# A change to a kernel

A Trainium2 kernel in raw Bass. Each change is traced through the code before it is run; then its result is given, and at the end why.

## The inputs

From the reference program:

~~~python
D_MODEL = 1024
BATCH = 1
SEQ = 128
DEPTH = 2
DEC_BATCH = 1
DEC_SEQ = 1024
PAST_LEN = 128
GRID_W = 64
MIXER_ORDER = ('rglru', 'pool')
N_MIXERS = len(MIXER_ORDER)
D_RNN = D_MODEL
N_LRU_BLOCKS = 4
LRU_BLOCK = D_RNN // N_LRU_BLOCKS
CONV_W = 4
CONV_LEFT = 2
LRU_C = 8.0
POOL_WINDOWS = (2, 4, 8, 16)
N_POOL_GROUPS = len(POOL_WINDOWS)
POOL_GROUP = D_MODEL // N_POOL_GROUPS
D_FF = -(-8 * D_MODEL // (3 * 256)) * 256
N_MOD = 6
EPS = 1e-6
POS_THETA = 10000.0
kernel_name = 'hybrid_rglru_pool_diffusion_step'
_drawn_inputs = setup_inputs
def setup_inputs(seed: int = 0) -> dict:
    key = jax.random.key(seed)
    ks = iter(jax.random.split(key, 48))
    d = D_MODEL
    def nrm(shape, scale):
        return jax.random.normal(next(ks), shape, jnp.float32) * scale
    def gain(shape):
        return 1.0 + nrm(shape, 0.05)
    def lru_lambda():
        u = jax.random.uniform(next(ks), (2, D_RNN), jnp.float32, 0.9, 0.999)
        a0 = u ** (1.0 / LRU_C)
        return jnp.log(a0) - jnp.log1p(-a0)
    inp = {}
    inp['x_prompt'] = nrm((BATCH, SEQ, d), 1.0)
    inp['x_sample'] = nrm((DEC_BATCH, DEC_SEQ, d), 1.0)
    inp['state_l0_rglru'] = nrm((DEC_BATCH, 2, D_RNN), 0.5)
    inp['c'] = nrm((DEC_BATCH, d), 1.0)
    inp['c_ctx'] = nrm((d,), 1.0)
    inp['l0_mod_w'] = nrm((d, N_MOD * d), 0.5 * d ** -0.5)
    inp['l0_mod_b'] = nrm((N_MOD * d,), 0.01)
    inp['l0_mix_pre_g'] = gain((d,))
    inp['l0_mix_post_g'] = gain((d,))
    inp['l0_w_in'] = nrm((d, 2 * D_RNN), d ** -0.5)
    inp['l0_conv_w'] = nrm((CONV_W, D_RNN), CONV_W ** -0.5)
    inp['l0_conv_b'] = nrm((D_RNN,), 0.01)
    inp['l0_gate_a_w'] = nrm((2, N_LRU_BLOCKS, LRU_BLOCK, LRU_BLOCK), LRU_BLOCK ** -0.5)
    inp['l0_gate_a_b'] = nrm((2, D_RNN), 0.01)
    inp['l0_gate_x_w'] = nrm((2, N_LRU_BLOCKS, LRU_BLOCK, LRU_BLOCK), LRU_BLOCK ** -0.5)
    inp['l0_gate_x_b'] = nrm((2, D_RNN), 0.01)
    inp['l0_lambda'] = lru_lambda()
    inp['l0_w_out'] = nrm((D_RNN, d), D_RNN ** -0.5)
    inp['l0_ffn_pre_g'] = gain((d,))
    inp['l0_ffn_post_g'] = gain((d,))
    inp['l0_ffn_w_in'] = nrm((d, 2 * D_FF), d ** -0.5)
    inp['l0_ffn_w_out'] = nrm((D_FF, d), D_FF ** -0.5)
    inp['l1_mod_w'] = nrm((d, N_MOD * d), 0.5 * d ** -0.5)
    inp['l1_mod_b'] = nrm((N_MOD * d,), 0.01)
    inp['l1_mix_pre_g'] = gain((d,))
    inp['l1_mix_post_g'] = gain((d,))
    inp['l1_pool_w'] = nrm((N_POOL_GROUPS, POOL_GROUP, POOL_GROUP), POOL_GROUP ** -0.5)
    inp['l1_pool_b'] = nrm((d,), 0.01)
    inp['l1_pool_scale'] = gain((d,))
    inp['l1_ffn_pre_g'] = gain((d,))
    inp['l1_ffn_post_g'] = gain((d,))
    inp['l1_ffn_w_in'] = nrm((d, 2 * D_FF), d ** -0.5)
    inp['l1_ffn_w_out'] = nrm((D_FF, d), D_FF ** -0.5)
    return inp
def setup_inputs(seed=0):
    import zlib
    import numpy as np
    out = dict(_drawn_inputs(seed))
    spreads = {}
    factors = {'state_l0_rglru': 8.0,
     'l0_mix_post_g': 4.17,
     'l0_gate_a_b': 36.849,
     'l0_gate_x_b': 8.0,
     'l0_ffn_pre_g': 3.031,
     'l0_ffn_post_g': 3.997,
     'l1_mod_b': 4.097,
     'l1_mix_pre_g': 4.377,
     'l1_mix_post_g': 4.257,
     'l1_pool_b': 35.158,
     'l1_pool_scale': 3.825,
     'l1_ffn_pre_g': 3.297,
     'l1_ffn_post_g': 4.248}
    for name, (base, spread) in spreads.items():
        noise = np.random.default_rng([zlib.crc32(name.encode()), seed]).standard_normal(out[name].shape)
        drawn = base * np.exp(spread * noise) if base else spread * noise
        out[name] = __import__('jax').numpy.asarray(drawn.astype(out[name].dtype))
    for name, factor in factors.items():
        out[name] = (out[name] * factor).astype(out[name].dtype)
    return out
~~~

## The kernel

This version passes the check below. Parts that the changes do not touch are left out, as marked.

~~~python
from contextlib import ExitStack
import numpy as np
import concourse.bass as bass
from concourse import mybir
F32 = mybir.dt.float32
F32R = mybir.dt.float32r
ALU = mybir.AluOpType
ACT = mybir.ActivationFunctionType
P = 128
D = 1024
KT = D // P
CTX = 128
LAT = 1024
T = CTX + LAT
NG = 3
GT = T // NG
DFF = 2816
HB = 2
NB = DFF // (HB * P)
# ... lines 20 to 70 left out
def landed_values():
    count, out = [0, 0], []
# ... lines 73 to 83 left out
O_XIN = 0
O_WOUT = O_XIN + 2 * T // P
O_FFN = [O_WOUT + 24, 0]
O_POOL = O_FFN[0] + 24 * NB
O_FFN[1] = O_POOL + 24
O_LAST = [start + 24 * (NB - 1) for start in O_FFN]
PAIRS = [0, 6 * NB]
# ... lines 91 to 100 left out
def program(nc, a, scratch_x, scratch_h, consts, outs):
    ctx = ExitStack()
    at = [(nc.sbuf_base + 31) // 32 * 32]
    def place(name, shape, dt, offset):
        return nc.alloc_sbuf_tensor_at(name, shape, dt, offset=offset)
# ... lines 106 to 116 left out
    mv_hi = place("mv_hi", [P, KT, T], F32R, r_hi)
    mv_lo = place("mv_lo", [P, KT, T], F32R, r_lo)
    x_old = place("x_old", [P, KT, T], F32, r_hi)
    wide = place("wide", [P, KT, T], F32, r_lo)
# ... lines 121 to 128 left out
    r_z = region(7 * T * 4)
    lru_a = place("lru_a", [P, 2, T], F32, r_z)
    lru_i = place("lru_i", [P, 2, T], F32, r_z + 2 * T * 4)
    lru_m = place("lru_m", [P, 2, T], F32, r_z + 4 * T * 4)
    lru_f = place("lru_f", [P, T], F32, r_z + 6 * T * 4)
    h_sum = place("h_sum", [P, 6, T], F32, r_z)
    hid_hi = place("hid_hi", [P, HB, T], F32R, r_z)
# ... lines 136 to 141 stand in the diff
    pool_d = place("pool_d", [P, 3, PL], F32, r_z)
    pool_g = place("pool_g", [P, 3, PL], F32, r_z + 3 * PL * 4)
    pos = place("pos", [P, NPOS], F32, r_z + 4 * D * 4)
    states_t = place("states_t", [16, P], F32, r_z + 6 * T * 4)
    acc = place("acc", [P, GT], F32, r_z + 7 * T * 4 - 2 * GT * 4)
    diag = place("diag", [P, GT], F32, r_z + 7 * T * 4 - GT * 4)
# ... lines 148 to 151 left out
    modv = place("modv", [P, 2, 48, 2], F32, region(2 * 96 * 4))
    coef = place("coef", [P, 2, 4, KT, 2], F32, region(2 * 4 * KT * 2 * 4))
# ... lines 154 to 159 left out
    with ctx:
        bank = [ctx.enter_context(nc.psum_tensor(f"bank{i}", [P, 512], F32)) for i in range(8)]
        NORM_BANK, MOD_BANK, T_BANKS = 6, 7, (4, 5, 7)
# ... lines 163 to 183 left out
        out_ready = sem("out_ready")
        out_taken = sem("out_taken")
        squares = sem("squares")
# ... lines 187 to 191 left out
        rstd_used = sem("rstd_used")
        t_ready, t_freed = sem("t_ready"), sem("t_freed")
        rstd_ready = sem("rstd_ready")
        x_new = sem("x_new")
        affine_ready = sem("affine_ready")
        mv_hi_done = sem("mv_hi_done")
        mv_ready = sem("mv_ready")
        x_stored = [sem(f"x_stored{g}") for g in range(NG)]
        x_loaded = [sem(f"x_loaded{g}") for g in range(NG)]
# ... lines 201 to 208 left out
        mixed_ready = sem("mixed_ready")
        gate_ready = sem("gate_ready")
        pair_ready = sem("pair_ready")
# ... lines 212 to 225 left out
        def group(t, g):
            return t[:, :, g * GT:(g + 1) * GT]
        def segments(g):
            return [(0, CTX, CTX_C), (CTX, GT, LAT_C)] if g == 0 else [(g * GT, (g + 1) * GT, LAT_C)]
        def released(w):
# ... lines 231 to 237 left out
            if item[0] == "pool":
                return out_ready, O_POOL + 24
            if item[0] in ("gate", "up"):
                return pair_ready, PAIRS[item[1]] + 6 * (item[2] + 1)
            return out_ready, O_FFN[item[1]] + 24 * (item[2] + 1)
        def slot(w):
            return w % 3
        def done_count(m):
# ... lines 246 to 251 stand in the diff
        @block.sync
        def _(sp):
# ... lines 254 to 335 left out
        def _(pe):
# ... lines 337 to 348 left out
            def as_split(n):
                def wait(part):
                    return lambda: pe.wait_ge(mv_ready, 4 * n + part + 1)
                return {2 * part: [wait(part)] for part in range(4)}
# ... lines 353 to 381 left out
            def norm_sum():
                n = sums[0]
                pe.wait_ge(acc_ready, n + 1)
                if n:
                    pe.wait_ge(rstd_used, n)
                for c in range(GT // P):
                    last = pe.matmul(bank[NORM_BANK][:, c:c + 1], acc[:, c * P:(c + 1) * P], ones[:, 0:1],
                                     start=True, stop=True)
                last.then_inc(sum_ready, 1)
                sums[0] += 1
            spreads = [0]
            def norm_spread():
                n = spreads[0]
                pe.wait_ge(diag_ready, n + 1)
                pe.matmul(bank[NORM_BANK][:, P:P + GT], ones[:, :], diag[:, :], start=True, stop=True
                          ).then_inc(spread_ready, 1)
                spreads[0] += 1
            def norm_both():
                norm_sum()
                norm_spread()
            def out_bank(n, i=None, per=0):
                free = bank_free(n)
                if free > 0:
                    pe.wait_ge(out_taken, free if i is None else i * per + free)
                return bank[out_bank_of(n)]
            def turn_x(t):
                pe.wait_ge(x_landed[t], 16)
                for half in range(2):
# ... lines 410 to 413 left out
                    last.then_inc(out_ready, 1)
# ... lines 415 to 437 left out
            pe.wait_ge(out_taken, O_WOUT)
            folds = {("branch", 2, 1): 8, ("branch", 2, 2): 9,
                     ("branch", 3, 0): 10, ("branch", 3, 1): 11, ("branch", 3, 2): 12}
            for item in MIX_PHASES:
# ... lines 442 to 459 left out
                for g in range(NG):
                    if (kind, n, g) in folds:
                        mod_fold(folds[kind, n, g])
                    for j in range(2):
                        if p >= 4:
                            pe.wait_ge(p_freed, p - 3)
                        product(bank[p % 4][:, 0:GT], columns(slot(w), j), moving_of(mv_hi, mv_lo, g), range(KT),
                                as_split(g) if item == ("rec", 0) and j == 0 else {}).then_inc(p_ready, 1)
                        p += 1
                if item == ("branch", 3):
                    pe.wait_ge(states_ready, 1)
                    pe.transpose(bank[NORM_BANK][0:16, 0:P], states[:, :], ident).then_inc(states_turned, 1)
# ... lines 472 to 480 stand in the diff
                        w = WEIGHT["w_out", m // 2]
                        pe.wait_ge(w_ready, w + 1)
                        product(out_bank(n)[:, 0:GT], columns(slot(w), m % 2), moving_of(mv_hi, mv_lo, g), range(KT),
                                as_split(NG + g) if (c, m) == (0, 0) else norms_at.get((c, g, m), {})
                                ).then_inc(out_ready, 1)
                        n += 1
                        done = n - O_WOUT
                        if done % 2 == 0 and 13 + done // 2 - 1 < 20:
                            mod_fold(13 + done // 2 - 1)
            def ffn_in(layer, b, g, j, i=None, gate_norms={}, up_norms={}):
                k = PAIRS[layer] + 6 * b + 2 * g + j
                wg, wu = WEIGHT["gate", layer, b], WEIGHT["up", layer, b]
                def at_round(v, per):
                    return v if i is None else i * per + v
                if g == 0 and j == 0:
                    pe.wait_ge(w_ready, at_round(wg + 1, 6))
                if k >= 2:
                    pe.wait_ge(silu_done, at_round(k - 1, 12))
                product(bank[2 * (k % 2)][:, 0:GT], columns(slot(wg), j), moving_of(mv_hi, mv_lo, g), range(KT),
                        gate_norms).then_inc(gate_ready, 1)
                if g == 0 and j == 0:
                    pe.wait_ge(w_ready, at_round(wu + 1, 6))
                if k >= 2:
                    pe.wait_ge(hid_ready, at_round(k - 1, 12))
                product(bank[2 * (k % 2) + 1][:, 0:GT], columns(slot(wu), j), moving_of(mv_hi, mv_lo, g), range(KT),
                        up_norms).then_inc(pair_ready, 1)
            def ffn_out(layer, b, g, m, i=None):
                n = O_FFN[layer] + 24 * b + KT * g + m
                wd = WEIGHT["down", layer, b]
                def at_round(v, per):
                    return v if i is None else i * per + v
                if m == 0:
                    if g == 0:
                        pe.wait_ge(w_ready, at_round(wd + 1, 6))
                    pe.wait_ge(hid_split, at_round(PAIRS[layer] + 6 * b + 2 * g + 2, 12))
                product(out_bank(n, i, 48)[:, 0:GT], columns(slot(wd), m, kt=HB), moving_of(hid_hi, hid_lo, g),
                        range(HB)).then_inc(out_ready, 1)
            def ffn_block(layer, b, i=None):
                m0, count = block_mods(layer, b)
                for g in range(NG):
                    for j in range(HB):
                        ffn_in(layer, b, g, j, i)
                        nth = 2 * g + j - 3
                        if 0 <= nth < count:
                            mod_fold(m0 + nth, i)
# ... lines 526 to 539 stand in the diff
                    for m in range(KT):
                        ffn_out(layer, 0, g, m)
                    if layer == 0 and g < 2:
                        mod_fold(20 + g)
            def ffn_rest(layer):
                with pe.Fori(0, LOOPS) as i:
# ... lines 546 to 574 stand in the diff
            pe.wait_ge(pool_ready_d, len(POOL_D))
            pe.wait_ge(pool_ready_g, len(POOL_G))
            def pool_out(g, m):
                gi, j = m // 2, m % 2
                product(out_bank(O_POOL + KT * g + m)[:, 0:GT],
                        lambda k: [t[:, slot(w), (gi * 2 + k) * 2 * P + j * P:(gi * 2 + k) * 2 * P + (j + 1) * P]
# ... lines 581 to 592 stand in the diff
                    ffn_in(1, NB - 1, g, j)
            pe.wait_ge(hid_split, PAIRS[1] + 6 * NB)
            def turn_y(g):
                pe.wait_ge(x_new, KT * (3 * NG + g + 1))
# ... lines 597 to 617 left out
        def _(act):
# ... lines 619 to 638 left out
            def split_hi(w, i=None):
# ... lines 640 to 643 left out
                if w >= 3:
                    s, v = released(w - 3)
                    act.wait_ge(s, v if i is None else i * (12 if s is pair_ready else 48) + v)
                elif w == 0:
# ... lines 648 to 657 stand in the diff
                act.activation(var[:, :], var[:, :], ACT.Sqrt).then_inc(rstd_ready, 1)
                stats[0] += 1
            affines = [0]
            def norm_hi(g):
                for part in range(4):
                    affines[0] += 1
                    act.wait_ge(affine_ready, affines[0])
# ... lines 665 to 681 stand in the diff
            act.wait_ge(out_ready, O_WOUT)
            for g in range(NG):
                norm_hi(g)
            def evacuate(item):
# ... lines 686 to 695 left out
                for g in range(NG):
# ... lines 697 to 699 left out
                    for j in range(2):
# ... lines 701 to 709 left out
                        else:
                            c0 = LP + g * GT - CTX
                            act.activation(rec[:, j, c0:c0 + GT], src[:, 0:GT], ACT.Copy).then_inc(p_freed, 1)
# ... lines 713 to 717 left out
            def gates(n):
                p = P_START["gates", n]
                for j in range(2):
                    for d in range(2):
# ... lines 722 to 727 left out
                        for dst, bias in ((lru_a, V_BA), (lru_i, V_BX)):
                            for g in range(NG):
                                act.wait_ge(p_ready, p + 1)
                                act.activation(dst[:, d, g * GT:(g + 1) * GT], bank[p % 4][:, 0:GT], ACT.Sigmoid,
                                               bias=vec[:, bias + col:bias + col + 1]).then_inc(p_freed, 1)
# ... lines 733 to 753 left out
            for g in range(NG):
                for t0, t1 in ((0, 2), (2, 8)):
                    act.wait_ge(mixed_ready, t1)
                    s0 = MIXED_AT[t0]
                    act.activation(group(mv_hi, g)[:, t0:t1], group(mixed, g)[:, s0:s0 + t1 - t0], ACT.Copy
                                   ).then_inc(mv_hi_done, 1)
# ... lines 760 to 762 left out
            def ffn_evacuate(layer, b, g, i=None, js=range(HB)):
                def at_round(v, per):
                    return v if i is None else i * per + v
                for j in js:
                    k = PAIRS[layer] + 6 * b + 2 * g + j
                    act.wait_ge(gate_ready, at_round(k + 1, 12))
                    if k >= 2:
                        act.wait_ge(hid_split, at_round(k - 1, 12))
                    act.activation(hid[:, k % 2, :], bank[2 * (k % 2)][:, 0:GT], ACT.Silu).then_inc(silu_done, 1)
                    act.wait_ge(hid_ready, at_round(k + 1, 12))
                    if b:
                        act.wait_ge(out_ready, at_round(O_FFN[layer] + 24 * (b - 1) + KT * (g + 1), 48))
                    act.activation(hid_hi[:, j, g * GT:(g + 1) * GT], hid[:, k % 2, :], ACT.Copy
                                   ).then_inc(hid_hi_done, 1)
            def ffn_block(layer, b, i=None, last=False):
                w = WEIGHT["gate", layer, b]
                split_hi(w + 2, i)
                for g in range(NG):
                    ffn_evacuate(layer, b, g, i)
# ... lines 782 to 800 stand in the diff
            def ffn_rest(layer):
                with act.Fori(0, LOOPS) as i:
                    ffn_block(layer, 1, i)
# ... lines 804 to 814 stand in the diff
                    if i:
                        act.wait_ge(begun, i)
                    k = tiles[i]
                    scale = 1.0 / WINDOWS[k // 2]
                    act.activation(buf[:, 0, PAD:PAD + CTX], wide[:, k, 0:CTX], ACT.Copy, scale=scale)
                    act.activation(buf[:, 0, 2 * PAD + CTX:2 * PAD + T], wide[:, k, CTX:T], ACT.Copy, scale=scale
# ... lines 821 to 823 left out
            act.wait_ge(affine_ready, affines[0])
# ... lines 825 to 828 left out
            for _, eng, i in sorted([(8 * i, "d", i) for i in range(len(POOL_D))] +
                                    [(12 * i, "g", i) for i in range(len(POOL_G))]):
                tiles, done, hi, of = ((POOL_D, pooled_d, pool_hi_d, of_d) if eng == "d" else
                                       (POOL_G, pooled_g, pool_hi_g, of_g))
# ... lines 833 to 840 stand in the diff
                    if t >= 4:
                        act.wait_ge(y_stored[t % 4], 16 * (t // 4))
                    for half in range(2):
                        n = 2 * t + half
                        act.wait_ge(t_ready, n + 1)
# ... lines 846 to 852 stand in the diff
            take_turned(NG - 1)
        @block.vector
        def _(dve):
# ... lines 856 to 902 left out
            def norm_stats(g):
                n = stats[0]
                dve.wait_ge(sum_ready, n + 1)
                link(dve.tensor_scalar(var[:, :], bank[NORM_BANK][:, 0:GT // P], 1.0 / D, EPS, ALU.mult, ALU.add))
                dve.reciprocal(var[:, :], var[:, :]).then_inc(var_ready, 1)
                dve.wait_ge(rstd_ready, n + 1)
                if n:
                    dve.wait_ge(spread_ready, n)
                dve.tensor_tensor(diag[:, :].rearrange("p (c t) -> p c t", t=P),
                                  ident.unsqueeze(1).to_broadcast([P, GT // P, P]),
                                  var[:, :].unsqueeze(2).to_broadcast([P, GT // P, P]), ALU.mult).then_inc(diag_ready, 1)
                dve.wait_ge(spread_ready, n + 1)
                stats[0] += 1
            rstd = bank[NORM_BANK][:, P:P + GT]
# ... lines 917 to 920 left out
            def times_rstd(out, g, then=lambda m: None):
                done = None
                for m in range(KT + 1):
                    if m < KT:
                        ins = dve.tensor_tensor(group(out, g)[:, m], group(y, g)[:, m], rstd, ALU.mult)
                        if m == KT - 1:
                            ins.then_inc(rstd_used, 1)
# ... lines 928 to 930 left out
                    if m:
                        if done is None:
                            dve.wait_ge(rstd_used, stats[0])
# ... lines 934 to 938 left out
            def post_norm(g, layer, n):
                norm_stats(g)
                loads[g] += 1
                dve.wait_ge(x_loaded[g], 16 * loads[g])
                def residual(k):
                    for t0, t1, c in segments(g):
                        ins = dve.scalar_tensor_tensor(out=y[:, k, t0:t1], in0=y[:, k, t0:t1],
                                                       scalar=coef[:, layer, n, k, c:c + 1], in1=x_old[:, k, t0:t1],
                                                       op0=ALU.mult, op1=ALU.add)
                    ins.then_inc(x_new, 1)
                times_rstd(y, g, residual)
            def affine(g, layer, n, shift, k):
                for t0, t1, c in segments(g):
                    ins = dve.tensor_scalar(wide[:, k, t0:t1], wide[:, k, t0:t1], coef[:, layer, n, k, c:c + 1],
                                            modv[:, layer, shift + k, c:c + 1], ALU.mult, ALU.add)
                if k % 2:
                    ins.then_inc(affine_ready, 1)
# ... lines 956 to 961 stand in the diff
                    dve.wait_ge(out_ready, n + 1)
                    src = bank[out_bank_of(n)][:, :].rearrange("p (k t) -> p k t", k=4)
# ... lines 964 to 966 left out
                    elif half == 0:
# ... lines 968 to 981 left out
                    ins.then_inc(out_taken, 1)
# ... lines 983 to 990 left out
            dve.wait_ge(out_taken, O_WOUT)
# ... lines 992 to 1016 left out
            dve.tensor_scalar(half_rate, s, 8.0, None, ALU.mult).then_inc(rate_ready, 1)
            for g in range(NG):
                dve.wait_ge(x_stored[g], 16)
# ... lines 1020 to 1038 left out
            def lru_step(s):
# ... lines 1040 to 1061 left out
                if d == 1:
                    dve.tensor_tensor(iv, lru_f[:, :], iv, ALU.add).then_inc(h_ready, 1)
# ... lines 1064 to 1072 left out
            for n in range(4):
                dve.wait_ge(h_loaded[n], 16)
                dve.wait_ge(p_freed, P_START["branch", n] + 6)
                for j in range(2):
                    k = MIXED_AT[2 * n + j]
                    dve.tensor_tensor(mixed[:, k, :], mixed[:, k, :], h_sum[:, 2 * (n % 3) + j, :], ALU.mult
                                      ).then_inc(mixed_ready, 1)
                for m in ((8, 9), (10, 11), (12,), (13, 14))[n]:
                    if m == 14:
                        dve.wait_ge(mixed_ready, KT)
                    mod_sum(m)
            def take_y(n, m, g):
                dve.wait_ge(out_ready, n + 1)
                dve.tensor_copy(y[:, m, g * GT:(g + 1) * GT], bank[out_bank_of(n)][:, 0:GT]).then_inc(out_taken, 1)
            def wout(c, g, ms=range(4)):
                for m in ms:
                    take_y(O_WOUT + 12 * c + 4 * g + m, 4 * c + m, g)
            def ffn_hidden(layer, b, g, i=None, js=range(HB)):
                def at_round(v, per):
                    return v if i is None else i * per + v
                for j in js:
                    k = PAIRS[layer] + 6 * b + 2 * g + j
                    dve.wait_ge(silu_done, at_round(k + 1, 12))
                    dve.wait_ge(pair_ready, at_round(k + 1, 12))
                    h = hid[:, k % 2, :]
                    dve.tensor_tensor(h, h, bank[2 * (k % 2) + 1][:, 0:GT], ALU.mult).then_inc(hid_ready, 1)
                    dve.wait_ge(hid_hi_done, at_round(k + 1, 12))
                    v = slice(g * GT, (g + 1) * GT)
                    dve.tensor_tensor(hid_lo[:, j, v], h, hid_hi[:, j, v].bitcast(F32), ALU.subtract
                                      ).then_inc(hid_split, 1)
            def ffn_add(layer, b, g, i=None):
                def at_round(v, per):
                    return v if i is None else i * per + v
                for m in range(KT):
                    n = O_FFN[layer] + 24 * b + KT * g + m
                    dve.wait_ge(out_ready, at_round(n + 1, 48))
                    dst, src = y[:, m, g * GT:(g + 1) * GT], bank[out_bank_of(n)][:, 0:GT]
                    if b == 0:
                        if m == 0:
                            dve.wait_ge(x_stored[g], 16 * (2 if layer == 0 else 4))
                        dve.tensor_copy(dst, src).then_inc(out_taken, 1)
                    else:
                        dve.wait_ge(out_taken, at_round(n - 23, 48))
                        dve.tensor_tensor(dst, dst, src, ALU.add).then_inc(out_taken, 1)
            def ffn_block(layer, b, i=None):
                m0, count = block_mods(layer, b)
                for g in range(NG):
                    for j in range(HB):
                        ffn_hidden(layer, b, g, i, js=[j])
                        nth = 2 * g + j - 1
                        if 0 <= nth < count:
                            mod_sum(m0 + nth, i)
                for g in range(NG):
                    ffn_add(layer, b, g, i)
            def ffn(layer, taking):
# ... lines 1128 to 1143 stand in the diff
                if layer == 0:
                    mod_sum(21)
# ... lines 1146 to 1159 left out
            def taking_wout(norm):
                if norm == "post 0":
                    wout(1, 0)
                    mod_take(0, 16, 40, 20)
# ... lines 1164 to 1173 stand in the diff
            gate_coef(0, 3, 40, G_FFNPOST)
            mod_take(1, 0, 48, 48)
# ... lines 1176 to 1179 left out
            ffn_add(0, NB - 1, 0)
            post_norm(0, 0, 3)
# ... lines 1182 to 1190 stand in the diff
                k = POOL_D[i]
                dve.wait_ge(pool_hi_d, i + 1)
                dve.tensor_tensor(mv_lo[:, k, :], y[:, k, :], mv_hi[:, k, :].bitcast(F32), ALU.subtract
# ... lines 1194 to 1201 left out
            def take_pooled(g):
                for m in range(KT):
                    n = O_POOL + KT * g + m
                    dve.wait_ge(out_ready, n + 1)
                    dve.tensor_scalar(y[:, m, g * GT:(g + 1) * GT], bank[out_bank_of(n)][:, 0:GT],
                                      vec[:, V_POOLB + m:V_POOLB + m + 1], vec[:, V_PSCALE + m:V_PSCALE + m + 1],
                                      ALU.add, ALU.mult).then_inc(out_taken, 1)
# ... lines 1209 to 1223 left out
        def _(pool):
# ... lines 1225 to 1229 left out
            def split_lo(w, i=None):
                item = next(x for x, n in WEIGHT.items() if n == w)
                q = Q[item]
                pool.wait_ge(w_hi_ready, w + 1 if i is None else i * 6 + (w + 1))
                pool.tensor_tensor(w_lo[:, slot(w), :], raw[:, q % 2, :], w_hi[:, slot(w), :].bitcast(F32),
# ... lines 1235 to 1248 stand in the diff
                        link(ins)
                sums[0] += 1
            def norm_lo(g):
                for part in range(4):
                    his[0] += 1
                    pool.wait_ge(mv_hi_done, his[0])
# ... lines 1255 to 1277 stand in the diff
            def u_split_lo(n, j):
                pool.wait_ge(u_hi_done, 2 * n + j + 1)
                pool.tensor_tensor(u_lo[:, j, :], u[:, j, :], u_hi[:, j, :].bitcast(F32), ALU.subtract
# ... lines 1281 to 1304 left out
            pool.wait_ge(mixed_ready, 2)
            pool.dma_start(h_sum[:, 0:2, :], scratch_h[:, 6:8, :]).then_inc(h_loaded[3], 16)
            split_next(("branch", 3))
            for g in range(NG):
                for t0, t1 in ((0, 2), (2, 8)):
                    his[0] += 1
                    pool.wait_ge(mv_hi_done, his[0])
                    s0 = MIXED_AT[t0]
                    ins = pool.tensor_tensor(group(mv_lo, g)[:, t0:t1], group(mixed, g)[:, s0:s0 + t1 - t0],
                                             group(mv_hi, g)[:, t0:t1].bitcast(F32), ALU.subtract)
                    ins.then_inc(mv_ready, (t1 - t0) // 2)
# ... lines 1316 to 1333 stand in the diff
                w = WEIGHT["gate", layer, b]
                split_lo(w + 2, i)
                if w + 3 in WEIGHTS:
                    split_lo(w + 3, i)
                    split_lo(w + 4, i)
            def ffn_rest(layer):
                with pool.Fori(0, LOOPS) as i:
                    ffn_block(layer, 1, i)
# ... lines 1342 to 1354 stand in the diff
            def pool_split(i):
                k = POOL_G[i]
                pool.wait_ge(pool_hi_g, i + 1)
                pool.tensor_tensor(mv_lo[:, k, :], y[:, k, :], mv_hi[:, k, :].bitcast(F32), ALU.subtract
                                   ).then_inc(pool_ready_g, 1)
            pool.memset(pool_g[:, 0, :], 0.0).then_inc(pool_pads_g, 1)
            for i, k in enumerate(POOL_G):
                pool.wait_ge(pool_src_g, i + 1)
                pool_tile(pool, pool_g, wide, y, const, k, link, pool_begun_g, i + 1, pooled_g)
# ... lines 1364 to 1378 stand in the diff
    c0, l0 = PAD, 2 * PAD + CTX
    src, dst, span, size = 0, 1, 1, PL
# ... lines 1381 to 1384 left out
        ins = eng.tensor_tensor(buf[:, dst, 0:size], buf[:, src, 0:size], buf[:, src, span:span + size], ALU.add)
# ... lines 1386 to 1393 left out
    for start, size in ((c0, CTX), (l0, LAT)):
        first = start - w // 2
        ins = eng.tensor_tensor(buf[:, src, first:first + left], buf[:, src, first:first + left],
                                const[:, e0:e0 + left], ALU.mult)
# ... lines 1398 to 1402 left out
    for start, t0, size in ((c0, 0, CTX), (l0, CTX, LAT)):
        first = start - w // 2
        ins = eng.tensor_tensor(out[:, k, t0:t0 + size], buf[:, src, first:first + size], h[:, k, t0:t0 + size],
                                ALU.subtract)
# ... lines 1407 to 1419 left out
    for layer in range(2):
# ... lines 1421 to 1424 left out
    for layer in range(2):
# ... lines 1426 to 1453 left out
def kernel(**inputs):
# ... lines 1455 to 1463 left out
    scratch_x = nc.dram_tensor("residual", [P, KT, T], F32).ap()
# ... lines 1465 to 1469 left out
~~~

## The check

Each version is built for the chip and then run in the instruction-level simulator with its race detector on. The run must end, and the outputs must be finite and agree with the reference within bounds. A version can fail by a data race, a semaphore race, a deadlock, NaN or inf, wrong values, a read of memory that it has not written, or a refusal by the build. The simulator fills memory that was never written with NaN and refuses most reads of bytes that still belong to an earlier tile.

## Change 1, to the kernel above

~~~diff
--- before.py
+++ after.py
@@ -136,6 +136,7 @@
     hid_lo = place("hid_lo", [P, HB, T], F32R, r_z + HB * T * 4)
     hid = place("hid", [P, 2, GT], F32, r_z + 2 * HB * T * 4)
     stage = place("stage", [P, 3, P], F32, r_z)
+    first_squares = place("first_squares", [P, KT, GT], F32, r_z)
     mod_sum_norms = place("mod_sum_norms", [P, 2, 2, 2 * P], F32, r_z + 2 * HB * T * 4 + 2 * GT * 4)
     mod_sum_branch = place("mod_sum_branch", [P, 2, 2, 2 * P], F32, r_z + 6 * T * 4 + P * 4)
     y_stage = place("y_stage", [P, 4, D], F32, r_raw)
@@ -246,6 +247,8 @@
             return (MOD_TURNS.index(m) if m < FIRST_MODS else m) + 1
         def mod_sums(m):
             return (mod_sum_branch if 8 <= m < 14 else mod_sum_norms)[:, (m - DIRECT) % 2]
+        def norm_squares_of(g, first):
+            return first_squares if first else group(wide, g)
         def grow(base, step, i, odd):
             return base + step * odd if i is None else base + step * odd + i * (2 * step)
         block = ctx.enter_context(nc.Block())
@@ -472,9 +475,9 @@
             n = O_WOUT
             pe.wait_ge(p_freed, P_TOTAL)
             pe.wait_ge(states_out, 1)
-            norms_at = {(1, 1, 5): {3: [norm_sum]}, (1, 1, 6): {0: [norm_spread]},
-                        (1, 2, 4): {1: [norm_sum], 6: [norm_spread]},
-                        (1, 2, 7): {1: [norm_sum], 6: [norm_spread]}}
+            norms_at = {(1, 1, 4): {6: [norm_sum]}, (1, 1, 5): {1: [norm_spread]},
+                        (1, 2, 4): {2: [norm_sum], 6: [norm_spread]},
+                        (1, 2, 6): {5: [norm_sum]}, (1, 2, 7): {1: [norm_spread]}}
             for c in range(2):
                 for g in range(NG):
                     for m in range(4 * c, 4 * c + 4):
@@ -526,14 +529,14 @@
                 for g in range(NG):
                     for m in range(KT):
                         ffn_out(layer, b, g, m, i)
-            def ffn_first(layer, split):
-                norm = {0: [norm_sum], 5: [norm_spread]}
+            def ffn_first(layer, split, up0={}, gate1={}, up1={}):
                 pe.wait_ge(out_taken, O_FFN[layer] - 4)
-                ffn_in(layer, 0, 0, 0, gate_norms=as_split(split), up_norms=norm)
-                pe.wait_ge(out_taken, O_FFN[layer])
-                ffn_in(layer, 0, 0, 1, up_norms=norm)
-                ffn_in(layer, 0, 1, 0, gate_norms=as_split(split + 1))
-                ffn_in(layer, 0, 1, 1, gate_norms=norm)
+                ffn_in(layer, 0, 0, 0, gate_norms=as_split(split), up_norms=up0)
+                pe.wait_ge(out_taken, O_FFN[layer] - 2)
+                ffn_in(layer, 0, 0, 1, gate_norms=gate1, up_norms=up1)
+                norm_both()
+                ffn_in(layer, 0, 1, 0, gate_norms=as_split(split + 1), up_norms={6: [norm_sum]})
+                ffn_in(layer, 0, 1, 1, gate_norms={3: [norm_spread]})
                 ffn_in(layer, 0, 2, 0, gate_norms=as_split(split + 2))
                 ffn_in(layer, 0, 2, 1)
                 for g in range(NG):
@@ -546,29 +549,27 @@
                     ffn_block(layer, 1, i)
                     ffn_block(layer, 2, i)
                 ffn_block(layer, NB - 2)
-            ffn_first(0, 2 * NG)
+            ffn_first(0, 2 * NG, gate1={2: [norm_sum], 6: [norm_spread]})
             ffn_rest(0)
             for g in range(NG):
                 for j in range(HB):
                     ffn_in(0, NB - 1, g, j)
-            def two_groups(out):
+            def outputs_and_norms(out):
                 for m in range(KT):
                     out(0, m)
-                for m in range(3):
+                for m in range(6):
                     out(1, m)
-                norm_sum()
-                for m in range(3, 5):
+                norm_both()
+                for m in range(6, KT):
                     out(1, m)
-                norm_spread()
-                for m in range(5, KT):
-                    out(1, m)
+                for m in range(6):
+                    out(2, m)
+                norm_both()
+                for m in range(6, KT):
+                    out(2, m)
             pe.wait_ge(hid_split, PAIRS[0] + 6 * NB)
-            two_groups(lambda g, m: ffn_out(0, NB - 1, g, m))
-            norm_both()
-            for m in range(KT):
-                ffn_out(0, NB - 1, 2, m)
-            for g in range(1, NG):
-                norm_both()
+            outputs_and_norms(lambda g, m: ffn_out(0, NB - 1, g, m))
+            for norm in range(4):
                 norm_both()
             w = WEIGHT["pool",]
             pe.wait_ge(w_ready, w + 1)
@@ -581,12 +582,8 @@
                                    for t in (w_hi, w_lo)],
                         lambda k: [t[:, 2 * gi + k, g * GT:(g + 1) * GT] for t in (mv_hi, mv_lo)],
                         range(2)).then_inc(out_ready, 1)
-            two_groups(pool_out)
-            norm_both()
-            for m in range(KT):
-                pool_out(2, m)
-            norm_both()
-            ffn_first(1, 3 * NG)
+            outputs_and_norms(pool_out)
+            ffn_first(1, 3 * NG, up0={0: [norm_sum], 4: [norm_spread]}, up1={3: [norm_sum], 7: [norm_spread]})
             ffn_rest(1)
             for g in range(NG):
                 for j in range(HB):
@@ -648,10 +645,10 @@
                     act.wait_ge(mod_done, done_count(STAGED - 1))
                 act.activation(w_hi[:, slot(w), :], raw[:, q % 2, :], ACT.Copy).then_inc(w_hi_ready, 1)
             stats = [0]
-            def norm_squares(g, sem_of, count):
+            def norm_squares(g, sem_of, count, first=False):
                 for m in range(KT):
                     act.wait_ge(sem_of, count(m))
-                    act.activation(group(wide, g)[:, m], group(y, g)[:, m], ACT.Square).then_inc(squares, 1)
+                    act.activation(norm_squares_of(g, first)[:, m], group(y, g)[:, m], ACT.Square).then_inc(squares, 1)
             def norm_root():
                 n = stats[0]
                 act.wait_ge(var_ready, n + 1)
@@ -665,17 +662,29 @@
                     v = slice(2 * part, 2 * part + 2)
                     act.activation(group(mv_hi, g)[:, v], group(wide, g)[:, v], ACT.Copy).then_inc(mv_hi_done, 1)
             news = [0]
-            def post_norm(g, taken):
-                norm_squares(g, out_taken, lambda m: taken(g, m))
-                norm_root()
-            def pre_norm(g, split=True):
+            stores = [0] * NG
+            def store_x(g):
+                act.dma_start(group(scratch_x, g), group(y, g)).then_inc(x_stored[g], 16)
+                stores[g] += 1
+            def load_x(g, free, count):
+                act.wait_ge(x_stored[g], 16 * stores[g])
+                act.wait_ge(free, count)
+                act.dma_start(group(x_old, g), group(scratch_x, g)).then_inc(x_loaded[g], 16)
+            def new_squares(g):
                 norm_squares(g, x_new, lambda m, n=news[0]: KT * n + m + 1)
                 news[0] += 1
-                norm_root()
-                if split:
-                    norm_hi(g)
+                store_x(g)
+            def norm_hi_shifted(g, layer, shift):
+                for k in range(KT):
+                    affines[0] += 1
+                    act.wait_ge(affine_ready, affines[0])
+                    for t0, t1, c in segments(g):
+                        ins = act.activation(mv_hi[:, k, t0:t1], wide[:, k, t0:t1], ACT.Identity,
+                                             bias=modv[:, layer, shift + k, c:c + 1])
+                    ins.then_inc(mv_hi_done, 1)
             for g in range(NG):
                 norm_squares(g, out_taken, lambda m: 6 * (g + 1))
+                store_x(g)
             for g in range(NG):
                 norm_root()
             split_hi(0)
@@ -782,19 +791,36 @@
                 if w + 3 in WEIGHTS:
                     split_hi(w + 3, i)
                     split_hi(w + 4, i)
-            def ffn_first(layer, taken):
+            def ffn_first(layer, taken, free):
                 w = WEIGHT["gate", layer, 0]
-                post_norm(0, taken)
-                pre_norm(0)
-                post_norm(1, taken)
+                def post_squares(g):
+                    load_x(g, out_ready, free(g))
+                    norm_squares(g, out_taken, lambda m: taken(g, m))
+                if layer == 0:
+                    act.wait_ge(mixed_ready, KT)
+                    norm_squares(0, out_taken, lambda m: O_WOUT + (m if m < 4 else 8 + m) + 1, first=True)
+                    load_x(0, out_ready, free(0))
+                else:
+                    post_squares(0)
+                norm_root()
+                new_squares(0)
+                post_squares(1)
+                norm_root()
+                norm_hi_shifted(0, layer, 24)
                 split_hi(w + 1)
-                pre_norm(1)
+                norm_root()
+                post_squares(2)
+                new_squares(1)
+                norm_root()
+                ffn_evacuate(layer, 0, 0)
+                new_squares(2)
+                norm_root()
+                norm_hi_shifted(1, layer, 24)
                 split_hi(w + 2)
-                ffn_evacuate(layer, 0, 0, js=[0])
-                post_norm(2, taken)
-                ffn_evacuate(layer, 0, 0, js=[1])
-                pre_norm(2)
-                ffn_evacuate(layer, 0, 1)
+                ffn_evacuate(layer, 0, 1, js=[0])
+                norm_root()
+                norm_hi_shifted(2, layer, 24)
+                ffn_evacuate(layer, 0, 1, js=[1])
                 ffn_evacuate(layer, 0, 2)
                 split_hi(w + 3)
                 split_hi(w + 4)
@@ -804,11 +830,24 @@
                     ffn_block(layer, 2, i)
                 ffn_block(layer, NB - 2)
                 ffn_block(layer, NB - 1)
-            ffn_first(0, lambda g, m: O_WOUT + 12 + 4 * (g + 1))
+            ffn_first(0, lambda g, m: O_WOUT + 12 + 4 * (g + 1), lambda g: O_WOUT + 12 + 4 * (g + 1))
             ffn_rest(0)
             for g in range(NG):
-                post_norm(g, lambda g, m: O_LAST[0] + KT * g + m + 1)
-                pre_norm(g, split=False)
+                load_x(g, pair_ready, PAIRS[0] + 6 * NB)
+            def last_squares(layer, g):
+                norm_squares(g, out_taken, lambda m: O_LAST[layer] + KT * g + m + 1)
+            last_squares(0, 0)
+            norm_root()
+            new_squares(0)
+            last_squares(0, 1)
+            norm_root()
+            last_squares(0, 2)
+            norm_root()
+            new_squares(1)
+            norm_root()
+            new_squares(2)
+            norm_root()
+            norm_root()
             affines[0] += 4 * NG
             def pool_source(i, tiles, buf, src, begun):
                 if i < len(tiles):
@@ -833,8 +872,10 @@
                 pool_source(i + 1, *of)
                 act.wait_ge(done, i + 1)
                 act.activation(mv_hi[:, tiles[i], :], y[:, tiles[i], :], ACT.Copy).then_inc(hi, 1)
-            ffn_first(1, lambda g, m: O_POOL + KT * g + (m | 1) + 1)
+            ffn_first(1, lambda g, m: O_POOL + KT * g + (m | 1) + 1, lambda g: O_POOL + KT * (g + 1))
             ffn_rest(1)
+            for g in range(NG):
+                load_x(g, pair_ready, PAIRS[1] + 6 * NB)
             act.wait_ge(w_ready, len(WEIGHTS))
             def take_turned(g):
                 for t in range(3 * g, 3 * g + 3):
@@ -846,7 +887,7 @@
                         act.activation(y_stage[:, t % 4, 4 * half * P:4 * (half + 1) * P], bank[T_BANKS[n % 3]][:, :],
                                        ACT.Copy).then_inc(t_freed, 1)
             for g in range(NG):
-                norm_squares(g, out_taken, lambda m: O_LAST[1] + KT * g + m + 1)
+                last_squares(1, g)
                 if g:
                     take_turned(g - 1)
                 norm_root()
@@ -956,6 +997,32 @@
             def pre_norm(g, layer, n, shift):
                 norm_stats(g)
                 times_rstd(wide, g, lambda k: affine(g, layer, n, shift, k))
+            pre_splits = [0]
+            def pre_norm_split(g, layer, n, shift):
+                norm_stats(g)
+                def lo(k):
+                    dve.wait_ge(mv_hi_done, HI_BEFORE_FFN + KT * pre_splits[0] + k + 1)
+                    for t0, t1, c in segments(g):
+                        ins = dve.scalar_tensor_tensor(out=mv_lo[:, k, t0:t1], in0=wide[:, k, t0:t1],
+                                                       scalar=modv[:, layer, shift + k, c:c + 1],
+                                                       in1=mv_hi[:, k, t0:t1].bitcast(F32),
+                                                       op0=ALU.add, op1=ALU.subtract)
+                    if k % 2:
+                        ins.then_inc(mv_ready, 1)
+                    elif k == KT - SPLIT_LAG:
+                        ins.then_inc(rstd_used, 1)
+                for k in range(KT):
+                    for t0, t1, c in segments(g):
+                        ins = dve.scalar_tensor_tensor(out=wide[:, k, t0:t1], in0=y[:, k, t0:t1],
+                                                       scalar=coef[:, layer, n, k, c:c + 1],
+                                                       in1=rstd[:, t0 - g * GT:t1 - g * GT],
+                                                       op0=ALU.mult, op1=ALU.mult)
+                    ins.then_inc(affine_ready, 1)
+                    if k >= SPLIT_LAG - 1:
+                        lo(k - SPLIT_LAG + 1)
+                for k in range(KT - SPLIT_LAG + 1, KT):
+                    lo(k)
+                pre_splits[0] += 1
             def take_x(t):
                 for half in range(2):
                     n = 2 * t + half
@@ -1128,16 +1195,16 @@
                 taking("post 0")
                 post_norm(0, layer, 1)
                 taking("pre 0")
-                pre_norm(0, layer, 2, 24)
+                pre_norm_split(0, layer, 2, 24)
                 taking("post 1")
                 post_norm(1, layer, 1)
-                taking("pre 1")
-                pre_norm(1, layer, 2, 24)
-                ffn_hidden(layer, 0, 0, js=[0])
+                taking("post 2")
                 post_norm(2, layer, 1)
-                ffn_hidden(layer, 0, 0, js=[1])
-                pre_norm(2, layer, 2, 24)
-                ffn_hidden(layer, 0, 1)
+                ffn_hidden(layer, 0, 0)
+                pre_norm_split(1, layer, 2, 24)
+                ffn_hidden(layer, 0, 1, js=[0])
+                pre_norm_split(2, layer, 2, 24)
+                ffn_hidden(layer, 0, 1, js=[1])
                 if layer == 0:
                     mod_sum(20)
                 ffn_hidden(layer, 0, 2)
@@ -1164,10 +1231,8 @@
                     gate_coef(0, 1, 16, G_MIXPOST)
                     scale_coef(0, 2, 32, G_FFNPRE)
                 elif norm == "pre 0":
-                    wout(1, 1, [0, 1])
-                elif norm == "post 1":
-                    wout(1, 1, [2, 3])
-                elif norm == "pre 1":
+                    wout(1, 1)
+                elif norm == "post 2":
                     wout(1, 2)
             ffn(0, taking_wout)
             mod_take(0, 40, 48, 48)
@@ -1182,9 +1247,10 @@
             ffn_add(0, NB - 1, 1)
             pre_norm(0, 1, 0, 0)
             ffn_add(0, NB - 1, 2)
-            for g in range(1, NG):
-                post_norm(g, 0, 3)
-                pre_norm(g, 1, 0, 0)
+            post_norm(1, 0, 3)
+            post_norm(2, 0, 3)
+            pre_norm(1, 1, 0, 0)
+            pre_norm(2, 1, 0, 0)
             for g in range(NG):
                 dve.wait_ge(x_stored[g], 16 * 3)
             def pool_split(i):
@@ -1235,14 +1301,14 @@
                                    ALU.subtract).then_inc(w_ready, 1)
             his = [0]
             sums = [0]
-            def norm_acc(g):
+            def norm_acc(g, first=False):
                 n = sums[0]
+                tiles = norm_squares_of(g, first)
                 for m in range(1, KT):
                     pool.wait_ge(squares, KT * n + m + 1)
                     if m == 1 and n:
                         pool.wait_ge(sum_ready, n)
-                    ins = pool.tensor_tensor(acc[:, :], group(wide, g)[:, 0] if m == 1 else acc[:, :],
-                                             group(wide, g)[:, m], ALU.add)
+                    ins = pool.tensor_tensor(acc[:, :], tiles[:, 0] if m == 1 else acc[:, :], tiles[:, m], ALU.add)
                     if m == KT - 1:
                         ins.then_inc(acc_ready, 1)
                     else:
@@ -1255,23 +1321,8 @@
                     v = slice(2 * part, 2 * part + 2)
                     pool.tensor_tensor(group(mv_lo, g)[:, v], group(wide, g)[:, v],
                                        group(mv_hi, g)[:, v].bitcast(F32), ALU.subtract).then_inc(mv_ready, 1)
-            stores = [0] * NG
-            news = [0]
-            def store_x(g, first=False):
-                if first:
-                    pool.wait_ge(out_taken, 6 * (g + 1))
-                else:
-                    news[0] += KT
-                    pool.wait_ge(x_new, news[0])
-                pool.dma_start(group(scratch_x, g), group(y, g)).then_inc(x_stored[g], 16)
-                stores[g] += 1
-            def load_x(g, free):
-                pool.wait_ge(x_stored[g], 16 * stores[g])
-                pool.wait_ge(out_ready, free)
-                pool.dma_start(group(x_old, g), group(scratch_x, g)).then_inc(x_loaded[g], 16)
             for g in range(NG):
                 norm_acc(g)
-                store_x(g, first=True)
             split_lo(0)
             for g in range(NG):
                 norm_lo(g)
@@ -1316,18 +1367,16 @@
             split_lo(WEIGHT["w_out", 2])
             split_lo(WEIGHT["w_out", 3])
             split_lo(WEIGHT["gate", 0, 0])
-            def ffn_first(layer, free):
+            def ffn_first(layer):
                 w = WEIGHT["gate", layer, 0]
-                for g in range(NG):
-                    load_x(g, free(g))
-                    norm_acc(g)
-                    if g == 1:
-                        split_lo(w + 1)
-                    norm_acc(g)
-                    store_x(g)
-                    norm_lo(g)
-                    if g == 1:
-                        split_lo(w + 2)
+                norm_acc(0, first=layer == 0)
+                norm_acc(0)
+                norm_acc(1)
+                split_lo(w + 1)
+                norm_acc(2)
+                norm_acc(1)
+                norm_acc(2)
+                split_lo(w + 2)
                 split_lo(w + 3)
                 split_lo(w + 4)
             def ffn_block(layer, b, i=None):
@@ -1342,13 +1391,10 @@
                     ffn_block(layer, 2, i)
                 ffn_block(layer, NB - 2)
                 ffn_block(layer, NB - 1)
-            ffn_first(0, lambda g: O_WOUT + 12 + 4 * (g + 1))
+            ffn_first(0)
             ffn_rest(0)
-            for g in range(NG):
-                load_x(g, O_LAST[0] + KT * (g + 1))
+            for g in (0, 0, 1, 2, 1, 2):
                 norm_acc(g)
-                norm_acc(g)
-                store_x(g)
             for g in range(NG):
                 pool.wait_ge(x_stored[g], 16 * 3)
             pool.wait_ge(states_stored, 16)
@@ -1364,15 +1410,16 @@
                 if i:
                     pool_split(i - 1)
             pool_split(len(POOL_G) - 1)
-            ffn_first(1, lambda g: O_POOL + KT * (g + 1))
+            ffn_first(1)
             ffn_rest(1)
             for g in range(NG):
-                load_x(g, O_LAST[1] + KT * (g + 1))
                 norm_acc(g)
 NEXT_GRANULES = {("rec", 0): [1], ("rec", 1): [2, 3], ("rec", 2): [4, 5], ("rec", 3): [6, 7],
                  ("branch", 0): [8, 9], ("branch", 1): [10], ("branch", 2): [11, 12], ("branch", 3): [13]}
 WEIGHTS = set(WEIGHT.values())
 MIXED_AT = [6, 7, 0, 1, 2, 3, 4, 5]
+HI_BEFORE_FFN = 4 * NG + 2 * NG
+SPLIT_LAG = 4
 POOL_D, POOL_G = (7, 6, 5, 3, 1), (4, 2, 0)
 def pool_tile(eng, buf, h, out, const, k, link, begun, nth, done):
     w = WINDOWS[k // 2]
~~~

### Trace

1. The diff, in order.
- `first_squares` at `r_z`: 8·384·4 = 12288 bytes. `norm_squares_of` picks it or `wide`.
- PE: `norms_at` is moved; `ffn_first` gets new hook places and waits `out_taken` at `O_FFN-2` instead of `O_FFN`; `outputs_and_norms` replaces `two_groups`.
- ACT: takes over `store_x`/`load_x`, gets `norm_hi_shifted`, and a new norm order.
- DVE: `pre_norm_split` writes `wide` and `mv_lo`; the order of norms and takes changes.
- Pool: loses the stores, the loads and the FFN `norm_lo`; `norm_acc` is reordered.
- Constants: `HI_BEFORE_FFN` = 18, `SPLIT_LAG` = 4.

2. Does `first_squares` hit live bytes? It covers 0..12288 of a 32256-byte region: `h_sum[0:2]` and part of `h_sum[2]`. ACT first does `act.wait_ge(mixed_ready, KT)`, and all eight `mixed` multiplies (the h_sum readers) carry that increment. `hid` starts at 18432, `mod_sum_norms` at 21504, `acc` at 29184, `diag` at 30720: none overlaps. `hid_hi`/`hid_lo` do, but their first writes follow four roots, hence `acc_ready` of norm 0. Pool reads `tiles` from the same helper with `first=layer == 0`, which matches ACT.

3. First squares counts. O_WOUT = 18. Output m<4 of group 0 has n = 18+m, so count 19+m. For m≥4, n = 30+(m-4) = 26+m, count 27+m. The lambda gives `O_WOUT + 8 + m + 1` = 27+m. These agree.

4. `x_old` lies on `mv_hi`. `load_x(g, out_ready, O_WOUT+12+4(g+1))` gives 34, 38, 42: PE has then finished c=1 of that group. In layer 1, O_POOL = 42+264 = 306 and the waits are 314, 322, 330, each a finished pool group. In the tails the wait is `pair_ready` 66 or 132, after every `ffn_in`. Store counts: 1 before layer 0, then 2, 3, 4, so loads wait 16, 32, 48, 64; DVE's `x_loaded` follows one per post norm. Each store follows the DVE's `x_new`, which follows the earlier load, so `scratch_x` is not overwritten under a read. `ffn_add` waits 16·2 or 16·4 before rewriting `y`. Each wait asks for the full 16 of each DMA, as the Trainium skill's DMA page requires, and consecutive stores on one semaphore are separated by the load's wait.

5. Norm order. ACT squares in `ffn_first`: post0, new0, post1, post2, new1, new2. Pool: 0,0,1,2,1,2. DVE: post0, pre0, post1, post2, pre1, pre2. The layer-0 tail has the same order on all three. PE has six norms each time: layer 0 has three in `norms_at`, then gate1, `norm_both`, and the split pair; layer 1 has two, then up0, up1, `norm_both`, split pair; the tail has 2+4.

6. Counts in `pre_norm_split`. `mv_hi_done` before FFN: 12 from the first norms and 2·3 from mixing = 18, then 8 per group; `HI_BEFORE_FFN + KT*pre_splits + k + 1` gives 19 first and 66 last. The pooling conversions use other semaphores. `affine_ready`: 12, then 24, then 12 from the unsplit norm, ACT's `affines` equally 48. `mv_ready`: 12+12 = 24 = 4·6 for `as_split(6)`, and four per group after (k odd); layer 1 starts at 36 = 4·9. The move of increments from Pool to DVE is ordered: DVE's first follows Pool's `acc_ready` chain.

7. Is the DVE read of its own `wide[k]` ordered? The Trainium skill's Vector page says a same-engine read after write needs a semaphore. `lo(k)` waits `mv_hi_done`, which ACT raises only after `affine_ready` for that k. That closes the read-after-write. It also closes the overwrite of `wide` by `mv_lo` in the same bytes, since ACT has read them. ACT's `modv` bias was written before `affine_ready` on the in-order DVE.

8. Is `rstd` released too early? `KT - SPLIT_LAG` = 4 and `lo(4)` runs at k=7, after the last multiply reading bank 6. Vector is strict FIFO, so its increment comes after that read. k=4 is even, so no doubled increment. Next `norm_sum` waits `rstd_used` n.

9. Layer 0 slots, deadlock walk. Norm 0's sum is at n=34, spread at n=35; DVE has taken 30..33, and six banks need only n-6 taken. Norm 1 is at n=38: its root follows `post_squares(1)`, which needs out_ready and out_taken 38; `wout(1, 1)` precedes pre0, so it is met. Norm 2: root 2 follows `split_hi(w + 1)`, whose slot held `("w_out", 2)`, last used at n=39. The sum is at n=40 and the spread at n=41, both later. The `released` line for w_out is left out; a release at the last use gives 40 and fits. Norm 3 needs takes up to 42, done at "post 2" before `post_norm(2)`; it sits in gate k=1. `norm_both` for norm 4 comes after both pairs, so DVE's `ffn_hidden(0,0)` and ACT's evacuation can finish first.

10. Norm 5: the sum is in up of k=2, needing only `acc` and rstd_used 8. ACT evacuates k=2, waits hid_ready 3; DVE does hidden k=2 before `pre_norm_split(2)`. The spread is in gate k=3, whose start waits silu_done 2 and hid_ready 2, already given; root 5 comes before evacuation of k=3. No cycle.

11. Banks at `O_FFN-2`. `out_bank_of` is left out. With six banks by n%6, n=38,39 lie in banks 2,3, so 40 taken frees them; 40,41 lie in 4,5. Layer 1's 328 is the same modulo 6. The first `ffn_out` waits `hid_split`, after DVE took all outputs, so banks 4 and 5 are covered.

12. `outputs_and_norms`: six outputs of group 1 (+8..+13) need +8 taken, done before post0. Outputs up to +21 need +16, done before pre0. The last two follow `norm_both`. Root of pre0 in the tail follows `last_squares(0, 1)`, needing +16, also available; the root of post1 needs +24, taken after pre0.

13. The layer-1 `taking` body is left out and the call "pre 1" vanished. The old PE issued all of `pool_out(2, m)` before post1's norm, which with six banks needed +18 taken by then, so group 2 was taken no later than "post 1", a name still called.

14. Operands: `scalar_tensor_tensor` takes one PSUM input (`rstd`); the split takes two SBUF inputs starting at partition 0; Identity takes a [P,1] bias. Value: `wide + shift - hi`, same sum as ACT rounds to `mv_hi`. Hook key 7 lies inside eight k steps; the body of `product` is left out.

15. Weighing: no fault found. The riskiest new access is the DVE writing `mv_lo` over `wide` while ACT reads it, closed by the `mv_hi_done` wait. The remaining risk is in the unprinted bank and release lines. The forecast is a pass.

Verdict before the run: it passes the check (chance of passing: 82 in 100).

### Result

The version passed the check.

## Why change 1 passed

A near version deadlocked:

~~~text
DeadlockException: Deadlock detected!
simulate(): machine quiescent with 9 timeline(s) still parked — deadlock:
  Core 0: PL waits for ACT, ACT waits for DVE, DVE waits for PE, PE waits for PL.
  The program has branches, so an instruction said to be still to come may never run.
  Core 0: PL is stuck at I-15170 (TensorTensor, kernel.py:1300): w_hi_ready (Sem121) is 51 and must be >= 52. ACT I-10220 (Activation, kernel.py:646) would add 1, but comes 2 instructions after I-10217, where ACT is stuck; 13 more instructions would add to it.
[cut]
~~~

From that version to this one:

~~~diff
--- before.py
+++ after.py
@@ -808,6 +808,6 @@
                 norm_root()
                 norm_hi_shifted(0, layer, 24)
+                split_hi(w + 1)
                 norm_root()
-                split_hi(w + 1)
                 post_squares(2)
                 new_squares(1)
~~~

The order on ACT holds it: `split_hi(w + 1)` stands before the second of the two roots, the one for norm 2 (post 1).

Layer 1 needs this. There norm 2's sum sits in `up0={0: [norm_sum], 4: [norm_spread]}`, and `ffn_in` first executes `pe.wait_ge(w_ready, at_round(wu + 1, 6))`. The sum therefore needs the up weight split. `split_lo(w + 1)` on Pool needs `w_hi_ready`, which ACT's `split_hi(w + 1)` raises.

The near version put `norm_root()` first. ACT then waits for `var_ready`, DVE for `sum_ready`, PE for `w_ready`, and Pool for `w_hi_ready`. The message gives this ring: Pool is stuck with 51 of 52, and the ACT instruction that would add 1 comes two after the one where ACT is stuck.

The value 52 means weight 51. That it is layer 1's up weight is likely: 33 layer-0 FFN weights and one pool weight precede that layer, but the mixing table is not printed. In layer 0 norm 2 is summed in `norms_at`, before `ffn_in`, so this ring does not arise there.

The rule comes from the code and the message: an engine must not wait for a result of PE work that itself waits on that engine's later instruction.

On a chip. No chip run of this version is shown, and a pass in the simulator leaves that open.

The trace in hindsight. The forecast was right, but no step traced the deciding ring. Step 9 notes "root 2 follows `split_hi(w + 1)`" for layer 0 only; step 5 lists layer 1's up0 hook without its `w_ready` wait; step 13 looks only at takes.

Step 4: "Each store follows the DVE's x_new" is false for the first three, which follow `out_taken` 6, 12 and 18.
Step 10: "whose start waits silu_done 2 and hid_ready 2": gate k=3 waits only for `silu_done` 2; `hid_ready` 2 guards the up product after it. Both are harmless.

Steps 9, 11, 12 and 13 guess six banks, step 9 guesses the release, and step 13 the layer-1 takes. The pass shows that this order runs without a fault; it does not prove the guesses.

To carry over. When norm sums are hooked into matmul products, list for each layer the weight wait in front of the product that carries each sum, and check that the engine splitting that weight does so before it waits for that norm's statistics.
